# A change to a kernel

A Trainium2 kernel in Tile for eight cores. Each change is traced through the code before it is run; then its result is given, and at the end why.

## The inputs

From the reference program:

~~~python
D_MODEL = 1024
BATCH = 1
SEQ = 1024
DEPTH = 2
N_META = 16
EXPAND = 2
D_INNER = EXPAND * D_MODEL
BLOCK = 128
ROPE_THETA = 10000.0
EPS = 1e-6
NEG_INF = -1e30
MLA_HEADS = 8
MLA_Q_RANK = 384
MLA_KV_RANK = 256
MLA_NOPE = 128
MLA_ROPE = 64
MLA_QK = MLA_NOPE + MLA_ROPE
MLA_V = 128
MLA_WIDTH = MLA_HEADS * MLA_V
SWA_HEADS = 8
SWA_KV_HEADS = 2
SWA_REP = SWA_HEADS // SWA_KV_HEADS
SWA_HEAD_DIM = 128
SWA_WINDOW = 128
SWA_WIDTH = SWA_HEADS * SWA_HEAD_DIM
SWA_KV_WIDTH = SWA_KV_HEADS * SWA_HEAD_DIM
LRU_WIDTH = D_INNER
LRU_BLOCKS = 16
LRU_BLOCK_DIM = LRU_WIDTH // LRU_BLOCKS
LRU_C = 8.0
CONV_WIDTH = 4
CONV_PAD_LEFT = 2
CONV_PAD_RIGHT = 1
EVEN_SPLITS = (MLA_Q_RANK, MLA_KV_RANK, MLA_ROPE, SWA_WIDTH, SWA_KV_WIDTH, SWA_KV_WIDTH, D_INNER)
EVEN_IN = MLA_Q_RANK + MLA_KV_RANK + MLA_ROPE + SWA_WIDTH + 2 * SWA_KV_WIDTH + D_INNER
ODD_SPLITS = (LRU_WIDTH, D_INNER)
ODD_IN = LRU_WIDTH + D_INNER
N_EVEN = (DEPTH + 1) // 2
N_ODD = DEPTH // 2
~~~

The reference program's inputs, by name, type and shape, before any split over the cores:

~~~text
x: bfloat16 [1, 1024, 1024]
meta_tokens: bfloat16 [16, 1024]
norm_g: bfloat16 [2, 1024]
even_w_in: bfloat16 [1, 1024, 4288]
mla_g_q_lat: bfloat16 [1, 384]
mla_g_kv_lat: bfloat16 [1, 256]
mla_w_uq: bfloat16 [1, 384, 8, 192]
mla_w_ukv: bfloat16 [1, 256, 8, 256]
mla_g_qn: bfloat16 [1, 192]
mla_g_kn: bfloat16 [1, 192]
swa_g_qn: bfloat16 [1, 128]
swa_g_kn: bfloat16 [1, 128]
swa_sink: bfloat16 [1, 8]
even_w_out: bfloat16 [1, 2048, 1024]
odd_w_in: bfloat16 [1, 1024, 4096]
lru_conv_w: bfloat16 [1, 4, 2048]
lru_conv_b: bfloat16 [1, 2048]
lru_w_a: bfloat16 [1, 2, 16, 128, 128]
lru_b_a: bfloat16 [1, 2, 2048]
lru_w_x: bfloat16 [1, 2, 16, 128, 128]
lru_b_x: bfloat16 [1, 2, 2048]
lru_lambda: bfloat16 [1, 2, 2048]
odd_w_out: bfloat16 [1, 2048, 1024]
~~~

## The kernel

This version passes the check below. Parts that the changes do not touch are left out, as marked.

~~~python
import numpy as np
import concourse.bass as bass
from concourse import mybir
from concourse.replica_groups import PhysicalAddress, get_dma_mask_from_physical, logical_to_physical_core_id
BF = mybir.dt.bfloat16
FP = mybir.dt.float32
HF = mybir.dt.float16
ACT = mybir.ActivationFunctionType
ALU = mybir.AluOpType
AX = mybir.AxisListType
W8 = ("core_a", "core_b", "hbm")
GROUPS = [list(range(8))]
T = 1040
# ... lines 14 to 69 left out
def kernel(tc, ins, outs):
    nc = tc.nc
    import contextlib
    te, ve, se, gp, sy = nc.tensor, nc.vector, nc.scalar, nc.gpsimd, nc.sync
# ... lines 74 to 84 left out
    with contextlib.ExitStack() as es:
        cst = es.enter_context(tc.sbuf_pool(name="cst", bufs=1))
        esp = contextlib.ExitStack()
        psS = esp.enter_context(tc.tile_pool(name="psS", bufs=1, space=bass.MemoryType.PSUM))
        esa = contextlib.ExitStack()
        psA = esa.enter_context(tc.tile_pool(name="psA", bufs=1, space=bass.MemoryType.PSUM))
        def ph(shape=(128, 512), dt=FP, name="h"):
            return psA.tile(list(shape), dt, name=name, tag="h", bufs=6)
        def psw(shape, dt=FP, name="sw"):
            return psS.tile(shape, dt, name=name, tag="sw", bufs=1)
        def psm(shape, dt=FP, name="sm"):
            return psS.tile(shape, dt, name=name, tag="sm", bufs=1)
        es0 = contextlib.ExitStack()
        p0 = es0.enter_context(tc.sbuf_pool(name="p0", bufs=1))
# ... lines 99 to 101 left out
        R_, M_ = slice(0, 1024), slice(1024, 1040)
# ... lines 103 to 106 left out
        xm = p0.tile([16, 1024], BF, name="xm", tag="th", bufs=2)
        xm2 = cst.tile([2, 1024], BF, name="xm2")
        con = cst.tile([128, con_np.shape[1]], BF, name="con")
# ... lines 110 to 119 left out
        gp.memset(rows1[:], 0.0)
        sy.dma_start(out=xt[:], in_=ins["x"][0])
        se.dma_start(out=xm[:], in_=ins["meta_tokens"][:, :])
        sy.dma_start(out=con[:, 0:576], in_=con_d[:, 0:576])
        se.dma_start(out=g0b[:], in_=ins["norm_g"][0:1, :].to_broadcast([128, 1024]))
        conh0 = con[:, 0:320].bitcast(HF)
        identh, onesh, perm64 = conh0[:, 0:128], conh0[:, 128:256], conh0[:, 256:320]
        identb, onesb = con[:, 320:448], con[:, 448:576]
# ... lines 128 to 132 left out
        GQN, GQR, GKN = 0, 1, 2
# ... lines 134 to 140 left out
        for h in range(2):
            ks_ = slice(4 * h, 4 * h + 4)
            sy.dma_start(out=w_sp[:, ks_, 0:704], in_=win[:, ks_, 0:704])
# ... lines 144 to 152 left out
        wps = ph(name="wps")
# ... lines 154 to 157 left out
        def rstd(out, in_, d, tmp):
            p = in_.shape[0]
            se.activation(tmp, in_, ACT.Ln, bias=epsc[0:p, :], scale=1.0 / d)
            se.activation(out, tmp, ACT.Exp, scale=-0.5)
# ... lines 162 to 167 left out
        junk = p0.tile([128, 1024], BF, name="junk", tag="mpt", bufs=3)
        junk2 = p0.tile([16, 1024], BF, name="junk2", tag="th", bufs=2)
        se.activation(junk[:], xt[:], ACT.Square, accum_out=zst[:])
        ve.tensor_tensor(junk2[:], xm[:], xm[:], ALU.mult)
        ve.tensor_reduce(mst[:], junk2[:], AX.X, ALU.add)
        rstd(zr[:], zst[:], 1024.0, zl[:])
        rstd(mrs[:], mst[:], 1024.0, mls[:])
        zt = p0.tile([128, 1024], HF, name="zt", tag="mpt", bufs=3)
# ... lines 176 to 178 left out
        for h in range(2):
            hs_ = slice(h * 512, h * 512 + 512)
            ve.scalar_tensor_tensor(zt[:, hs_], xt[:, hs_], zr[:, 0:1], g0b[:, hs_], ALU.mult, ALU.mult)
            zp = ph([128, 4, 128], HF, name="zps")
            zps.append(zp)
            for k in range(4):
                kk = 4 * h + k
                te.transpose(zp[:, k], zt[:, kk * 128:(kk + 1) * 128], identh)
# ... lines 187 to 193 left out
        def nosync(a, b):
            tc.add_manual_dep(a.ins, b.ins.name,
                              mybir.DependencyInfo(mybir.DependencyClass.NoSync, mybir.DependencyReason.DATA),
                              reason="issue order")
        def gate_dma(trig):
            n = len(paced)
            m = gp.memset(pace[:, n:n + 1], 0.0)
# ... lines 201 to 209 left out
        zm = p0.tile([16, 1024], HF, name="zm", tag="th", bufs=2)
        ve.scalar_tensor_tensor(zm[:], xm[:], mrs[:], g0b[0:16], ALU.mult, ALU.mult)
        zpm = psw([128, 8, 16], HF, name="zpm")
        for k in range(8):
            te.transpose(zpm[:, k], zm[:, k * 128:(k + 1) * 128], identh[0:16, 0:16])
# ... lines 215 to 226 left out
        row1(GQN, ins["mla_g_qn"][:, 0:128])
# ... lines 228 to 230 left out
        row1(GKN, ins["mla_g_kn"][:, 0:128])
# ... lines 232 to 238 left out
        sy.dma_start(out=sink[:], in_=ins["swa_sink"][0:1, 0:1].to_broadcast([128, 1]))
# ... lines 240 to 243 left out
        met = p0.tile([128, 8, 16], HF, name="met")
        kp2 = p0.tile([128, 2, 144], HF, name="kp2")
        cols0 = cst.tile([128, 32], FP, name="cols0")
        rps0 = psm([128, 32], BF, name="rps0")
        te.transpose(rps0[:], rows0[:], identb[0:32, 0:32])
        ve.tensor_copy(cols0[:], rps0[:])
        lps = []
        for col, nb in ((0, 3), (384, 2)):
            lp = ph([128, nb, 144], name="lp")
# ... lines 253 to 258 left out
            se.activation(sq[:], lp[:], ACT.Square)
            lps.append(sq)
        pp = psm([64, 144], name="pp")
        for k in range(8):
            te.matmul(pp[:], w_sp[:, k, 640:704], zc[:, k], start=k == 0, stop=k == 7)
        lst = [ph((128, 144), name="lst")[:] for _ in range(2)]
        rs = p0.tile([128, 2, 144], FP, name="lrs")
        rl = p0.tile([128, 2, 144], FP, name="lrl")
        def lat_stats(i, nb, dim):
            for b in range(nb):
                te.matmul(lst[i], onesb, lps[2 * i + 1][:, b], start=b == 0, stop=b == nb - 1)
            rstd(rs[:, i], lst[i], dim, rl[:, i])
        def lat_out(i, nb, off, mb):
            lp = lps[2 * i]
            r3 = rs[:, i:i + 1]
            ve.tensor_tensor(sndA[:, off:off + nb * 128].rearrange("p (b f) -> p b f", b=nb), lp[:, :, 0:128],
                             r3[:, :, 0:128].to_broadcast([128, nb, 128]), ALU.mult)
            return ve.tensor_tensor(met[:, mb:mb + nb], lp[:, :, 128:144],
                                    r3[:, :, 128:144].to_broadcast([128, nb, 16]), ALU.mult)
        lat_stats(0, 3, 384.0)
        psq = p0.tile([64, 144], BF, name="psq")
        se.activation(psq[:], pp[:], ACT.Square)
# ... lines 281 to 284 left out
        pst = psw([128, 2, 144], name="pst")
        te.matmul(pst[:, 0], onesb[0:64, :], psq[:], start=True, stop=True)
        te.matmul(pst[0:64, 1], identh[0:64, 0:64], pab[:, 0], start=True, stop=False)
# ... lines 288 to 293 left out
        ve.tensor_copy(met[:, 5], kp2[:, 0, 128:144])
# ... lines 295 to 301 left out
        wuf = p0.tile([128, 3, 256], HF, name="wuf")
        wkf = p0.tile([128, 2, 256], HF, name="wkf")
        for k in range(2):
            gpi = gp.tensor_scalar(wkf[:, k], wukv[:, k], cols0[:, GKL + k:GKL + k + 1], 1.0, ALU.mult, ALU.mult)
            nosync(gpi, acopy)
        for k in range(3):
            gpi = gp.tensor_scalar(wuf[:, k, 0:192], wuq[:, k], cols0[:, GQL + k:GQL + k + 1], 1.0, ALU.mult, ALU.mult)
            nosync(gpi, acopy)
        gp.tensor_copy(wuf[:, :, 192:224], wuf[:, :, 160:192])
        gp.tensor_copy(wuf[:, :, 224:256], wuf[:, :, 128:160])
        gs = p0.tile([128, 2, T], HF, name="gs")
        CS = (slice(0, 512), slice(512, 1024))
        def gate(m, c, alloc, act=False):
# ... lines 315 to 317 left out
            (se.copy if act else ve.tensor_copy)(gs[:, m, CS[c]], gb[:])
        def gate_meta():
            gm = ph([128, 2, 16], name="gm")
            for m in range(2):
                for k in range(8):
                    te.matmul(gm[:, m], w_g[:, k, m], zc[:, k, 128:144], start=k == 0, stop=k == 7)
            ve.tensor_copy(gs[:, :, M_], gm[:])
        def silu(m):
            th = p0.tile([128, T], HF, name="thg", tag="th", bufs=2)
            se.activation(th[:], gs[:, m], ACT.Tanh, scale=0.5)
            ve.tensor_scalar(th[:], th[:], 1.0, 0.5, ALU.add, ALU.mult)
            ve.tensor_tensor(gs[:, m], th[:], gs[:, m], ALU.mult)
        sqq = p0.tile([128, T], BF, name="sqq", tag="th", bufs=2)
        qraw = p0.tile([128, T], HF, name="qraw", tag="qraw")
        qm = psm([128, 16], name="qm")
        for c in range(2):
            qb = ph(name="qb")
            for k in range(8):
                te.matmul(qb[:], w_q[:, k], zall[:, 4 * c:4 * c + 4, k, :], start=k == 0, stop=k == 7)
            se.activation(sqq[:, CS[c]], qb[:], ACT.Square)
            ve.tensor_scalar(qraw[:, CS[c]], qb[:], cols0[:, SGQ:SGQ + 1], None, ALU.mult)
        for k in range(8):
            te.matmul(qm[:], w_q[:, k], zc[:, k, 128:144], start=k == 0, stop=k == 7)
        se.activation(sqq[:, M_], qm[:], ACT.Square)
        ve.tensor_scalar(qraw[:, M_], qm[:], cols0[:, SGQ:SGQ + 1], None, ALU.mult)
# ... lines 343 to 356 stand in the diff
        ssq = psw([128, 9], name="ssq")
        qstats(ssq, [(sqq, 128)])
        scq = p0.tile([128, 9], FP, name="scq")
        nscq = p0.tile([128, 9], FP, name="nscq")
        qscale(nscq, scq, ssq, 128)
        cols = cst.tile([128, 64], FP, name="cols")
        rps1 = psw([128, 64], BF, name="rps1")
        te.transpose(rps1[:], rows1[:], identb[0:64, 0:64])
        ve.tensor_copy(cols[:], rps1[:])
        mm_ = psm([128, 5, 16], name="mm_")
        ksq = p0.tile([128, T], BF, name="ksq", tag="sqt", bufs=2)
        rkb = p0.tile([128, T], FP, name="rkb", tag="D")
        k1T = p0.tile([128, T], HF, name="k1T")
        k2T = p0.tile([128, T], HF, name="k2T")
        q1T = p0.tile([128, T], HF, name="q1T")
        q2T = p0.tile([128, T], HF, name="q2T")
        sq1 = p0.tile([128, T], BF, name="sq1", tag="sqt", bufs=2)
        sq2 = p0.tile([128, T], BF, name="sq2", tag="th", bufs=2)
        tmg = p0.tile([128, T], HF, name="tmg")
        t_i = gp.tensor_scalar(tmg[:], tab[:, 2], cols[:, GQR:GQR + 1], 1.0, ALU.mult, ALU.mult)
        qab = p0.tile([128, 2, T], HF, name="qab")
        for q in range(2):
            q_i = gp.tensor_tensor(qab[:, q], qraw[:], tab[:, q], ALU.mult)
            nosync(q_i, t_i)
        k1p, k2p = [], []
        for c in range(2):
            kk = ph(name="k1p")
            k1p.append(kk)
            for k in range(2):
                te.matmul(kk[:], wkf[:, k, 0:128],
                          latA[:, 4 * c:4 * c + 4, SKV + k * 128:SKV + k * 128 + 128], start=k == 0, stop=k == 1)
            se.activation(ksq[:, CS[c]], kk[:], ACT.Square)
        for k in range(2):
            te.matmul(mm_[:, 2], wkf[:, k, 0:128], met[:, 3 + k], start=k == 0, stop=k == 1)
        te.matmul(mm_[:, 3], duph, met[:, 5], start=True, stop=True)
        se.activation(ksq[:, M_], mm_[:, 2], ACT.Square)
        def uq(co, c):
            pb = ph(name="uq")
            for k in range(3):
# ... lines 396 to 404 stand in the diff
            return p_
        def q2(c):
            p_ = uq(128, c)
            ve.tensor_tensor(q2T[:, CS[c]], p_[:], tmg[:, CS[c]], ALU.mult)
            se.activation(sq2[0:64, CS[c]], p_[0:64], ACT.Square)
        q10 = q1(0)
        for c in range(2):
            rk_ = ph(name="rkp")
            te.matmul(rk_[:], onesb, ksq[:, CS[c]], start=True, stop=False)
            te.matmul(rk_[:], selh, latA[:, 4 * c:4 * c + 4, SKP:SKP + 128], start=False, stop=True)
            se.activation(rkb[:, CS[c]], rk_[:], ACT.Ln, bias=epsc[:], scale=1.0 / 192)
        te.matmul(mm_[:, 4], onesb, ksq[:, M_], start=True, stop=False)
        te.matmul(mm_[:, 4], selh, met[:, 5], start=False, stop=True)
        se.activation(rkb[:, M_], mm_[:, 4], ACT.Ln, bias=epsc[:], scale=1.0 / 192)
        se.activation(sq1[:, CS[0]], q10[:], ACT.Square)
        spl = cst.tile([128, 4], FP, name="spl")
        ab = cst.tile([128, 4], FP, name="ab")
# ... lines 422 to 427 stand in the diff
        for b in range(2):
            for k in range(8):
                te.matmul(kp[:, b], w_sp[:, k, 704 + b * 128:704 + b * 128 + 128], zc[:, k],
                          start=k == 0, stop=k == 7)
        for c in range(2):
            se.activation(rkb[:, CS[c]], rkb[:, CS[c]], ACT.Exp, scale=-0.5)
        se.activation(rkb[:, M_], rkb[:, M_], ACT.Exp, scale=-0.5)
        sqk = p0.tile([128, 2, 144], BF, name="sqk")
        se.activation(sqk[:], kp[:], ACT.Square)
        q11 = q1(1)
        kst = ph([128, 2, 144], name="kst")
        te.matmul(kst[:], onesb, sqk[:], start=True, stop=True)
        for c in range(2):
            k2 = ph(name="k2p")
            k2p.append(k2)
            te.matmul(k2[:], duph, latA[:, 4 * c:4 * c + 4, SKP:SKP + 128], start=True, stop=True)
        krs = p0.tile([128, 2, 144], FP, name="krs")
        krl = p0.tile([128, 2, 144], FP, name="krl")
        rstd(krs[:], kst[:], 128.0, krl[:])
# ... lines 447 to 452 stand in the diff
        kn_ = p0.tile([128, 2, 144], HF, name="kn_")
        ve.scalar_tensor_tensor(kn_[:], kp[:], cols0[:, SGK:SGK + 1], krs[:], ALU.mult, ALU.mult)
        kab = p0.tile([128, 2, 2, 144], HF, name="kab")
# ... lines 456 to 461 stand in the diff
        te.matmul(kro[:], permh, kab[:, 1], start=False, stop=True)
        ve.tensor_copy(sndB[:, SKS:SKS + 256].rearrange("p (b f) -> p b f", b=2), kro[:, :, 0:128])
        latB = p0.tile([128, 8, NB], HF, name="latB")
        kcopy = gate_dma(coll(latB[:], sndB[:], "s2", repeat="R p f -> S p R f"))
        for c in range(2):
            ve.tensor_tensor(k2T[:, CS[c]], k2p[c][:], rkb[:, CS[c]], ALU.mult)
        q2(1)
        vv = p0.tile([128, 9, 128], HF, name="vv")
        for t0 in (0, 4, 8):
            nt = 4 if t0 < 8 else 1
            n = 128 if t0 < 8 else 16
            vp = ph([128, 4, 128], name="vp")
            for t in range(t0, t0 + nt):
                for k in range(2):
# ... lines 476 to 495 stand in the diff
        for c in range(8):
            ld(w0[:, 2 * c:2 * c + 2], w0v[:, 2 * c:2 * c + 2], kcopy)
        w1r = cst.tile([128, 8, 4, 128], BF, name="w1r")
        w1v = ins["odd_w_in"][0].rearrange("(k p) e -> p k e", p=128)
        ld(w1r[:, :, 0:2], w1v[:, :, bass.ds(pid * 256, 256)].rearrange("p k (j f) -> p k j f", j=2), kcopy)
        ld(w1r[:, :, 2:4], w1v[:, :, bass.ds(pid * 256 + 2048, 256)].rearrange("p k (j f) -> p k j f", j=2), kcopy)
        wlr = cst.tile([128, 2, 2, 2, 128], BF, name="wlr")
        for q, nm in enumerate(("lru_w_a", "lru_w_x")):
            for d in range(2):
                ld(wlr[:, q, d], ins[nm][0, d].rearrange("j p e -> p j e"), kcopy)
        w1f = w1r.bitcast(HF) if hasattr(w1r, "bitcast") else w1r[:].bitcast(HF)
        ld(xm2[:], ins["meta_tokens"][bass.ds(pid * 2, 2), :], kcopy)
        se.preload_act_table(ACT.Tanh)
        ksT = p0.tile([128, T], HF, name="ksT")
        vsw = p0.tile([128, 8, 128], HF, name="vsw")
        vsmw = p0.tile([16, 128], HF, name="vsmw")
        def kv_swa():
            ve.tensor_copy(ksT[:, R_].rearrange("p (r f) -> p r f", r=8), latB[:, :, bass.ds(g4 * 128 + SKS, 128)])
            ve.tensor_copy(ksT[:, M_], met[:, bass.ds(g4 + 6, 1), :].rearrange("p a f -> p (a f)"))
            ve.tensor_copy(vsw[:], latB[:, :, bass.ds(g4 * 128 + SVS, 128)])
            ve.tensor_copy(vsmw[:], vsm[:, bass.ds(g4 * 128, 128)])
        nsink = p0.tile([128, 1], FP, name="nsink")
        ve.tensor_scalar(nsink[:], sink[:], -1.0, None, ALU.mult)
        ys = [cst.tile([128, 8, 130], BF, name="ys%d" % m) for m in range(2)]
        snm = p0.tile([128, 9], FP, name="snm")
        sl_ = p0.tile([128, 9], FP, name="sl_")
        gp.memset(snm[:], 0.0)
        gp.memset(sl_[:], 0.5)
# ... lines 524 to 527 left out
        gp.memset(onec[:], -1.0)
        sinkf = p0.tile([128, 1], FP, name="sinkf")
        ve.tensor_copy(sinkf[:], sink[:])
        st = {}
# ... lines 532 to 537 left out
        def swa_s(t):
# ... lines 539 to 541 left out
            sc = psw([128, 400], name="sc")
            st["sc", t] = sc
            if t == 8:
                te.matmul(sc[0:n, 0:128], qt, ksT[:, 0:128], start=True, stop=False)
                te.matmul(sc[0:n, 0:128], identb[0:16, 0:16], masks[0:16, 256:384], start=False, stop=True)
                te.matmul(sc[0:n, 128:144], qt, ksT[:, M_], start=True, stop=True)
            else:
                if 0 < t < 7:
# ... lines 550 to 552 left out
                    te.matmul(sc[:, 0:256], identb, masks[:, 0:256], start=False, stop=True)
                else:
                    kb = 1 if t == 0 else 6
                    mo = 128 if t == 0 else 0
                    te.matmul(sc[:, 128:256], qt, ksT[:, kb * 128:kb * 128 + 128], start=True, stop=False)
                    te.matmul(sc[:, 128:256], identb, masks[:, mo:mo + 128], start=False, stop=True)
                te.matmul(sc[:, 256:384], qt, ksT[:, tc0:tc0 + 128], start=True, stop=True)
                te.matmul(sc[:, 384:400], qt, ksT[:, M_], start=True, stop=True)
        def swa_max(t):
            n = 128 if t < 8 else 16
            _, lo, hi, _ = kbs_of(t)
            ve.tensor_reduce(smr[0:n, t:t + 1], st["sc", t][0:n, lo:hi], AX.X, ALU.max)
            ve.tensor_scalar(snm[0:n, t:t + 1], smr[0:n, t:t + 1], nscq[0:n, t:t + 1], nsink[0:n, :], ALU.mult, ALU.min)
        def swa_exp(t):
            n = 128 if t < 8 else 16
            _, lo, hi, _ = kbs_of(t)
            pt = p0.tile([128, 400], HF, name="spt", tag="spt", bufs=2)
            st["pt", t] = pt
            se.activation(pt[0:n, lo:hi], st["sc", t][0:n, lo:hi], ACT.Exp, bias=snm[0:n, t:t + 1],
                          scale=scq[0:n, t:t + 1], accum_out=sl_[0:n, t:t + 1])
            se.activation(ssk[0:n, t:t + 1], snm[0:n, t:t + 1], ACT.Exp, bias=sinkf[0:n, :])
        def swa_norm(t):
            n = 128 if t < 8 else 16
            _, lo, hi, _ = kbs_of(t)
            c_ = slice(t, t + 1)
            pt = st["pt", t]
            eng = gp if t < 7 else ve
            eng.tensor_tensor(slv[0:n, c_], sl_[0:n, c_], ssk[0:n, c_], ALU.add)
            if t < 7:
                gp.tensor_tensor(slv[0:n, c_], slv[0:n, c_], onec[0:n, :], ALU.pow)
            else:
                ve.reciprocal(slv[0:n, c_], slv[0:n, c_])
            eng.tensor_scalar(pt[0:n, lo:hi], pt[0:n, lo:hi], slv[0:n, c_], 1.0, ALU.mult, ALU.mult)
        def swa_tr(t):
            n = 128 if t < 8 else 16
            kbs, _, _, mcol = kbs_of(t)
            nk = len(kbs)
            pt = st["pt", t]
            ptp = psm([128, 8, 128], HF, name="ptp")
            st["ptp", t] = ptp
            for i, (co, kb) in enumerate(kbs):
                te.transpose(ptp[:, i, 0:n], pt[0:n, co:co + 128], identh[0:n, 0:n])
            te.transpose(ptp[0:16, 3, 0:n], pt[0:n, mcol:mcol + 16], identh[0:n, 0:n])
            pts = p0.tile([128, 4, 128], HF, name="pts", tag="pts", bufs=2)
            st["pts", t] = pts
            se.copy(pts[:, 0:nk, 0:n], ptp[:, 0:nk, 0:n])
            se.copy(pts[0:16, 3, 0:n], ptp[0:16, 3, 0:n])
        def swa_pv(t):
            n = 128 if t < 8 else 16
            kbs, _, _, _ = kbs_of(t)
            pts = st["pts", t]
            op_ = st["ptp", t][:, 4:6].rearrange("p a f -> p (a f)").bitcast(FP)
            for i, (co, kb) in enumerate(kbs):
                te.matmul(op_[:, 0:n], vsw[:, kb], pts[:, i, 0:n], start=i == 0, stop=False)
            te.matmul(op_[:, 0:n], vsmw[:], pts[0:16, 3, 0:n], start=False, stop=True)
            if t < 8:
                ve.tensor_tensor(ys[1][:, t, 0:128], op_[:, 0:128], gs[:, 1, t * 128:t * 128 + 128], ALU.mult)
# ... lines 610 to 634 stand in the diff
            sb_ = pbig("ms")
            st["sb", t] = sb_
            for c in range(2):
                te.matmul(sb_[0:n, CS[c]], q1T[:, ts_], k1T[:, CS[c]], start=True, stop=False)
            for c in range(2):
                te.matmul(sb_[0:n, CS[c]], q2T[:, ts_], k2T[:, CS[c]], start=False, stop=True)
        def mla_max(t):
            n = 128 if t < 8 else 16
            ve.tensor_reduce(mxr[0:n, t:t + 1], st["sb", t][0:n], AX.X, ALU.max)
            ve.scalar_tensor_tensor(nmx[0:n, t:t + 1], mxr[0:n, t:t + 1], mxm[0:n, t:t + 1], nscm[0:n, t:t + 1],
                                    ALU.max, ALU.mult)
        def mla_exp(t):
            n = 128 if t < 8 else 16
            pt = p0.tile([128, T], HF, name="mpt", tag="mpt", bufs=3)
            st["mpt", t] = pt
            se.activation(pt[0:n, R_], st["sb", t][0:n], ACT.Exp, bias=nmx[0:n, t:t + 1], scale=scm[0:n, t:t + 1],
                          accum_out=lsum[0:n, 0, t:t + 1])
            se.activation(pt[0:n, M_], sms[0:n, t], ACT.Exp, bias=nmx[0:n, t:t + 1], accum_out=lsum[0:n, 1, t:t + 1])
        def mla_tr(t):
            n = 128 if t < 8 else 16
            ts_ = slice(t * 128, t * 128 + n)
            tp = pmid([128, 8, 128], HF, name="mtp")
            for kb in range(8):
                te.transpose(tp[:, kb, 0:n], st["mpt", t][0:n, kb * 128:kb * 128 + 128], identh[0:n, 0:n])
            ve.tensor_copy(pT[:, 0:8, ts_], tp[:, :, 0:n])
        def mla_norm(t, eng):
            n = 128 if t < 8 else 16
            c_ = slice(t, t + 1)
            pt = st["mpt", t]
            eng.tensor_tensor(lsum[0:n, 2, c_], lsum[0:n, 0, c_], lsum[0:n, 1, c_], ALU.add)
            if eng is ve:
                ve.reciprocal(lsum[0:n, 2, c_], lsum[0:n, 2, c_])
# ... lines 667 to 695 stand in the diff
            k0, nk = HK[g]
            hp = hps[g]
            first = True
            for k in range(k0, k0 + nk):
                ds_ = slice(k * 128, k * 128 + 128)
                te.matmul(hp[:, k - k0, 0:128], xt[:, ds_], identb, start=first, stop=False, skip_group_check=True)
                first = False
                te.matmul(hp[:, k - k0, 128:130], xm2[:, ds_], identb[0:2, 0:2], start=False, stop=False, skip_group_check=True)
        def out_part(g, m):
            k0, nk = HK[g]
            hp = hps[g]
            for k in range(k0, k0 + nk):
                ds_ = slice(k * 128, k * 128 + 128)
                for r in range(8):
                    te.matmul(hp[:, k - k0], w0[:, m * 8 + r, ds_], yr[m][:, r],
                              start=False, stop=m == 1 and r == 7, skip_group_check=True)
        yr = [cst.tile([128, 8, 130], BF, name="yr%d" % m) for m in range(2)]
        esa.close()
        esb = contextlib.ExitStack()
        psB = esb.enter_context(tc.tile_pool(name="psB", bufs=1, space=bass.MemoryType.PSUM))
        def pbig(name):
# ... lines 717 to 740 stand in the diff
            te.matmul(qrb[:], identh, qab[:, 0, CS[c]], start=True, stop=False)
            te.matmul(qrb[:], permh, qab[:, 1, CS[c]], start=False, stop=True)
            se.copy(qsT[:, CS[c]], qrb[:])
        qrm = pmid([128, 16], name="qrm")
        te.matmul(qrm[:], identh, qab[:, 0, M_], start=True, stop=False)
        te.matmul(qrm[:], permh, qab[:, 1, M_], start=False, stop=True)
        se.copy(qsT[:, M_], qrm[:])
        vm2 = pmid([16, 2, 128], HF, name="vm2")
        for b in range(2):
            te.transpose(vm2[:, b], vmc[:, b], identh)
# ... lines 751 to 810 stand in the diff
        for k in range(8):
            f_i = gp.tensor_scalar(w1f[:, k], w1r[:, k], colsg[:, G1 + k:G1 + k + 1], 1.0, ALU.mult, ALU.mult)
            nosync(f_i, fold_after)
        hps[2] = pmid([128, 3, 130], name="hp2")
        out_res(2)
        for g in range(3):
            out_part(g, 0)
        es0.close()
        es1 = contextlib.ExitStack()
        p1 = es1.enter_context(tc.sbuf_pool(name="p1", bufs=1))
        hT = p1.tile([128, 8, 130], FP, name="hT")
        hsq = p1.tile([128, 8, 130], BF, name="hsq")
        hss = psm([128, 130], name="hss")
        for g, (k0, nk) in enumerate(HK):
            out_part(g, 1)
            se.activation(hsq[:, k0:k0 + nk], hps[g][:, 0:nk], ACT.Square)
            ve.tensor_copy(hT[:, k0:k0 + nk], hps[g][:, 0:nk])
        for k in range(8):
            te.matmul(hss[:], onesb, hsq[:, k], start=k == 0, stop=k == 7)
        fill(22)
        hrs = p1.tile([128, 130], FP, name="hrs")
        hrl = p1.tile([128, 130], FP, name="hrl")
        rstd(hrs[:], hss[:], 1024.0, hrl[:])
        z1s = [p1.tile([128, 4, 130], HF, name="z1s%d" % h) for h in range(2)]
        z1 = [p1.tile([128, 8, 4, 130], HF, name="z1_%d" % h, tag="z1_%d" % h) for h in range(2)]
        for h in range(2):
            ve.tensor_tensor(z1s[h][:], hT[:, 4 * h:4 * h + 4], hrs[:].unsqueeze(1).to_broadcast([128, 4, 130]), ALU.mult)
# ... lines 838 to 841 left out
        h_i = gp.tensor_copy(hhi[:], hT[:, :, 0:128])
        nosync(h_i, trig_z1)
        gp.tensor_tensor(hlo[:], hT[:, :, 0:128], hhi[:], ALU.subtract)
        zgate = gp.memset(epsc2[:], 0.0)
# ... lines 846 to 852 left out
        psC = es.enter_context(tc.tile_pool(name="psC", bufs=1, space=bass.MemoryType.PSUM))
        def b3(name, slot):
            return psC.tile([128, 1536], FP, name=name, tag="b3" + slot, bufs=1)
        def m1(name, shape=(128, 512)):
            return psC.tile(list(shape), FP, name=name, tag="m1", bufs=2)
# ... lines 858 to 860 left out
        for j in range(2):
            gp.memset(us[j][:, 0:2], 0.0)
            gp.memset(us[j][:, T + 2:T + 3], 0.0)
# ... lines 864 to 881 left out
        def conv(j, mid=None):
            for c0, c1 in CH + ((1024, 1040),):
# ... lines 884 to 886 left out
                ve.tensor_scalar(xcs[j][:, c0:c1], o[:], cols[:, CB + j:CB + j + 1], None, ALU.add)
# ... lines 888 to 895 left out
        def ri_th(j, d, q):
            rb = rbs[j, d, q]
            th = p1.tile([128, T], HF, name="thl", tag="thl%d" % q, bufs=2)
# ... lines 899 to 901 left out
        def a_exp(j, d):
            sc_ = spl[:, d * 2 + j:d * 2 + j + 1]
            a = p1.tile([128, T], FP, name="a", tag="a", bufs=3)
            se.activation(a[:], ths[j, d, 0][:], ACT.Exp, bias=sc_, scale=sc_)
            as_[j, d] = [a]
        t1_i = []
        def t1_(j, d):
            th = ths[j, d, 1]
            t1 = p1.tile([128, T], HF, name="t1", tag="t1", bufs=3)
            gp.tensor_scalar(th[:], th[:], 1.0, 1.0, ALU.add, ALU.mult)
            t1_i.append(gp.tensor_tensor(t1[:], th[:], xcs[j][:], ALU.mult))
            as_[j, d, "t"] = t1
        def a_sq(j, d):
            a = as_[j, d][0]
            ve.tensor_scalar(a[:], a[:], 1.0, None, ALU.min)
            a2 = p1.tile([128, T], FP, name="a2", tag="a2", bufs=3)
            ve.tensor_tensor(a2[:], a[:], a[:], ALU.mult)
            as_[j, d].append(a2)
        def sqrt_(j, d):
            s = p1.tile([128, T], HF, name="s", tag="s", bufs=3)
            se.activation(s[:], as_[j, d][1][:], ACT.Sqrt, bias=0.0625, scale=-0.0625)
            as_[j, d].append(s)
        def scan(j, d):
            a, _, s = as_[j, d]
            bb = p1.tile([128, T], HF, name="bb", tag="bb", bufs=2)
            ve.tensor_tensor(bb[:], as_[j, d, "t"][:], s[:], ALU.mult)
            h_ = p1.tile([128, T], HF, name="h_", tag="h%d" % d, bufs=2)
# ... lines 929 to 939 left out
        def g1_th(j, c):
            th = gth[j, c] = p1.tile([128, 512], HF, name="thg", tag="thg", bufs=2)
# ... lines 942 to 946 left out
        def ysend(j):
            hs = p1.tile([128, 1024], HF, name="hs", tag="hs", bufs=1)
# ... lines 949 to 1014 left out
        for q in range(4):
            for k in range(2):
                kk = 2 * q + k
                te.matmul(fps[q][:, k * 128:k * 128 + 128], hhi[:, kk], identb, start=k == 0, stop=False, skip_group_check=True)
                te.matmul(fps[q][:, k * 128:k * 128 + 128], hlo[:, kk], identb, start=False, stop=False, skip_group_check=True)
        def fpart(q, j):
            for r in range(8):
                te.matmul(fps[q][:, 0:256], y1r[j][:, r], w2[:, 2 * r + j, q * 256:q * 256 + 256], start=False,
                          stop=j == 1 and r == 7, skip_group_check=True)
        for q in range(4):
            fpart(q, 0)
        for _ in range(14):
            te.matmul(fps[3][:, 512:1024], hhi[:, 0], w2[:, 0, 0:512], start=True, stop=True, skip_group_check=True)
        ysend(1)
        fin = p1.tile([128, 4, 256], BF, name="fin")
        fall = [p1.tile([128, 8, 256], BF, name="fall%d" % q, tag=("z1_0", "z1_1", "a2", "a2")[q],
                        bufs=(1, 1, 3, 3)[q]) for q in range(4)]
        ov = outs[0][0].rearrange("(r p) f -> p r f", p=128)
        for q in range(4):
            nosync(gp.memset(fall[q][:, 1:8], 0.0), t1_i[-1])
# ... lines 1035 to 1057 left out
~~~

## The check

Each version is built for the chip and then run in the instruction-level simulator with its race detector on. The run must end, and the outputs must be finite and agree with the reference within bounds. A version can fail by a data race, a semaphore race, a deadlock, NaN or inf, wrong values, a read of memory that it has not written, or a refusal by the build. The simulator fills memory that was never written with NaN and refuses most reads of bytes that still belong to an earlier tile. Tile gives a tile its slot at its first write; tiles of one tag take their slots in the order in which the code first writes them, while other ready work may be reordered; a deadlock over slots is found when the kernel is built. The race detector takes semaphore waits and drains, with what follows from them, as order. Queue order serves between TensorE's matmuls and transposes, except in the row-tile case below; on another engine it does not order a compute instruction's write after an earlier compute instruction's read, whatever the distance. It also counts as data races, when nothing orders them, two engines on one PSUM bank and 32-partition quadrant, reads included; two matmuls from different row tiles of one tiling mode into one bank and quadrant; and two Pool instructions in which different Q7 cores both read or both write the same 16 partitions, the cores being counted from each operand's start partition. A wait on an engine's compute instruction covers its earlier compute instructions. Most reads of SBUF or PSUM bytes last written under another tensor's name are refused, padding included.

## Change 1, to the kernel above

~~~diff
--- before.py
+++ after.py
@@ -343,14 +343,29 @@
         gate(1, 0, ph)
         gate(1, 1, ph, True)
         gate_meta()
-        def qstats(out, sqs):
-            for t in (8, 0, 1, 2, 3, 4, 5, 6, 7, 9):
+        mq = ph([128, 3, 16], name="mq")
+        def uqm(i, co):
+            for k in range(3):
+                te.matmul(mq[:, i], wuf[:, k, co:co + 128], met[:, k], start=k == 0, stop=k == 2)
+        uqm(0, 0)
+        uqm(1, 128)
+        sq8 = p0.tile([128, 2, 16], BF, name="sq8")
+        se.activation(sq8[:, 0], mq[:, 0], ACT.Square)
+        se.activation(sq8[0:64, 1], mq[0:64, 1], ACT.Square)
+        te.matmul(mq[:, 2], onesb, sq8[:, 0], start=True, stop=False)
+        te.matmul(mq[:, 2], onesb[0:64, :], sq8[0:64, 1], start=False, stop=True)
+        rs8 = p0.tile([128, 16], FP, name="rs8")
+        rl8 = p0.tile([128, 16], FP, name="rl8")
+        rstd(rs8[:], mq[:, 2], 192.0, rl8[:])
+        ve.tensor_scalar(rs8[:], rs8[:], 192.0 ** -0.5, None, ALU.mult)
+        def qstats(out, sqs, tiles=(8, 0, 1, 2, 3, 4, 5, 6, 7, 9)):
+            for t in tiles:
                 n, c, lo = (128, 8, 0) if t == 8 else (16, 8, 1024) if t == 9 else (128, t, t * 128)
                 for i, (s_, pr) in enumerate(sqs):
                     te.matmul(out[0:n, c:c + 1], s_[0:pr, lo:lo + n], onesb[0:pr, 0:1],
                               start=i == 0, stop=i == len(sqs) - 1)
         def qscale(nsc, sc, ss, d):
-            tmp = p0.tile([128, 9], FP, name="qsl", tag="qsl", bufs=2)
+            tmp = p0.tile(list(ss.shape), FP, name="qsl", tag="qsl", bufs=2)
             rstd(sc[:], ss[:], float(d), tmp[:])
             ve.tensor_scalar(nsc[:], sc[:], -float(d) ** -0.5, None, ALU.mult)
             ve.tensor_scalar(sc[:], sc[:], float(d) ** -0.5, None, ALU.mult)
@@ -396,9 +411,6 @@
                 te.matmul(pb[:], wuf[:, k, co:co + 128],
                           latA[:, 4 * c:4 * c + 4, k * 128:k * 128 + 128], start=k == 0, stop=k == 2)
             return pb
-        def uqm(i, co):
-            for k in range(3):
-                te.matmul(mq[:, i], wuf[:, k, co:co + 128], met[:, k], start=k == 0, stop=k == 2)
         def q1(c):
             p_ = uq(0, c)
             ve.tensor_scalar(q1T[:, CS[c]], p_[:], cols[:, GQN:GQN + 1], None, ALU.mult)
@@ -422,6 +434,9 @@
         bh = cst.tile([128, 8], FP, name="bh")
         ve.tensor_scalar(spl[:], cols[:, LAM:LAM + 4], -1.0, None, ALU.mult)
         ve.tensor_tensor(ab[:], spl[:], cols[:, LAM:LAM + 4], ALU.max)
+        ve.scalar_tensor_tensor(q1T[:, M_], mq[:, 0], cols[:, GQN:GQN + 1], rs8[:], ALU.mult, ALU.mult)
+        q8b = p0.tile([128, 16], FP, name="q8b")
+        ve.tensor_tensor(q8b[:], mq[:, 1], rs8[:], ALU.mult)
         se.activation(ab[:], ab[:], ACT.Exp, scale=-1.0)
         se.activation(ab[:], ab[:], ACT.Ln, bias=1.0)
         kp = psw([128, 2, 144], name="kp")
@@ -447,6 +462,8 @@
         se.activation(sq1[:, CS[1]], q11[:], ACT.Square)
         for c in range(2):
             ve.scalar_tensor_tensor(k1T[:, CS[c]], k1p[c][:], cols[:, GKN:GKN + 1], rkb[:, CS[c]], ALU.mult, ALU.mult)
+        ve.scalar_tensor_tensor(k1T[:, M_], mm_[:, 2], cols[:, GKN:GKN + 1], rkb[:, M_], ALU.mult, ALU.mult)
+        ve.tensor_tensor(k2T[:, M_], mm_[:, 3], rkb[:, M_], ALU.mult)
         np1 = ph([128, 256], name="np1")
         for k in range(8):
             te.matmul(np1[:], zc[:, k, 0:128], w_sp[:, k, 960:1216], start=k == 0, stop=k == 7)
@@ -456,6 +473,7 @@
         for q in range(2):
             ve.tensor_tensor(kab[:, q], kn_[:], town[:, q:q + 1, :].to_broadcast([128, 2, 144]), ALU.mult)
         se.copy(sndB[:, SVS:SVS + 256], np1[:])
+        ve.tensor_tensor(q2T[:, M_], q8b[:], tmg[:, M_], ALU.mult)
         q2(0)
         kro = psw([128, 2, 144], name="kro")
         te.matmul(kro[:], identh, kab[:, 0], start=True, stop=False)
@@ -476,20 +494,11 @@
                     lt = latA[:, t, SKV + k * 128:SKV + k * 128 + 128] if t < 8 else met[:, 3 + k]
                     te.matmul(vp[0:n, t - t0], lt, wkf[:, k, 128:256], start=k == 0, stop=k == 1)
             se.copy(vv[0:n, t0:t0 + nt], vp[0:n, 0:nt])
-        mq = ph([128, 2, 16], name="mq")
-        ve.scalar_tensor_tensor(k1T[:, M_], mm_[:, 2], cols[:, GKN:GKN + 1], rkb[:, M_], ALU.mult, ALU.mult)
-        ve.tensor_tensor(k2T[:, M_], mm_[:, 3], rkb[:, M_], ALU.mult)
-        uqm(0, 0)
-        uqm(1, 128)
-        se.activation(sq1[:, M_], mq[:, 0], ACT.Square)
-        se.activation(sq2[0:64, M_], mq[0:64, 1], ACT.Square)
-        ve.tensor_scalar(q1T[:, M_], mq[:, 0], cols[:, GQN:GQN + 1], None, ALU.mult)
-        ve.tensor_tensor(q2T[:, M_], mq[:, 1], tmg[:, M_], ALU.mult)
         ve.tensor_copy(met[:, 6:8], kro[:, :, 128:144])
-        ssm = ph([128, 9], name="ssm")
-        qstats(ssm, [(sq1, 128), (sq2, 64)])
-        scm = p0.tile([128, 9], FP, name="scm")
-        nscm = p0.tile([128, 9], FP, name="nscm")
+        ssm = ph([128, 8], name="ssm")
+        qstats(ssm, [(sq1, 128), (sq2, 64)], range(8))
+        scm = p0.tile([128, 8], FP, name="scm")
+        nscm = p0.tile([128, 8], FP, name="nscm")
         qscale(nscm, scm, ssm, 192)
         w0 = cst.tile([128, 16, 1024], BF, name="w0")
         w0v = ins["even_w_out"][0].rearrange("(k p) f -> p k f", p=128)
@@ -610,25 +619,60 @@
             else:
                 ve.tensor_tensor(ys[1][:, :, 128:130], op_[:, 0:16].rearrange("p (s f) -> p s f", s=8),
                                  gs[:, 1, M_].rearrange("p (s f) -> p s f", s=8), ALU.mult)
-        sms = p0.tile([128, 9, 16], FP, name="sms")
-        mxm = p0.tile([128, 9], FP, name="mxm")
-        mxr = p0.tile([128, 9], FP, name="mxr")
-        nmx = p0.tile([128, 9], FP, name="nmx")
-        lsum = p0.tile([128, 3, 9], FP, name="lsum")
+        sms = p0.tile([128, 8, 16], FP, name="sms")
+        mxm = p0.tile([128, 8], FP, name="mxm")
+        mxr = p0.tile([128, 8], FP, name="mxr")
+        nmx = p0.tile([128, 8], FP, name="nmx")
+        lsum = p0.tile([128, 3, 8], FP, name="lsum")
         pT = p0.tile([128, 9, T], HF, name="pT", tag="A")
         gp.memset(nmx[:], 0.0)
         gp.memset(lsum[:], 0.5)
         def mla_meta():
-            smm = pmid([128, 9, 16], name="smm")
-            for t in range(9):
-                n = 128 if t < 8 else 16
-                te.matmul(smm[0:n, t], q1T[:, t * 128:t * 128 + n], k1T[:, M_], start=True, stop=False)
-                te.matmul(smm[0:n, t], q2T[:, t * 128:t * 128 + n], k2T[:, M_], start=False, stop=True)
-            gp.memset(sms[:], 0.0)
-            ve.tensor_copy(sms[:, 0:8], smm[:, 0:8])
-            ve.tensor_copy(sms[0:16, 8], smm[0:16, 8])
-            ve.tensor_reduce(mxm[:], sms[:], AX.X, ALU.max)
-            ve.tensor_tensor(sms[:], sms[:], scm[:].unsqueeze(2).to_broadcast([128, 9, 16]), ALU.mult)
+            smm = pmid([128, 8, 16], name="smm")
+            for t in range(8):
+                te.matmul(smm[:, t], q1T[:, t * 128:t * 128 + 128], k1T[:, M_], start=True, stop=False)
+                te.matmul(smm[:, t], q2T[:, t * 128:t * 128 + 128], k2T[:, M_], start=False, stop=True)
+            ve.tensor_reduce(mxm[:], smm[:], AX.X, ALU.max)
+            ve.tensor_tensor(sms[:], smm[:], scm[:].unsqueeze(2).to_broadcast([128, 8, 16]), ALU.mult)
+        m8 = {}
+        def m8_s():
+            t8 = m8["t"] = psm([128, 512], name="t8")
+            s8 = m8["s"] = t8[:, 0:144].rearrange("p (b f) -> p b f", b=9)
+            for kb in range(9):
+                ks_, n = (slice(kb * 128, kb * 128 + 128), 128) if kb < 8 else (M_, 16)
+                te.matmul(s8[0:n, kb], k1T[:, ks_], q1T[:, M_], start=kb == 0, stop=False, skip_group_check=True)
+                te.matmul(s8[0:n, kb], k2T[:, ks_], q2T[:, M_], start=False, stop=False, skip_group_check=True)
+        def m8_max():
+            r8 = p0.tile([128, 16], BF, name="r8")
+            ve.tensor_reduce(r8[:], m8["s"][:, 0:8].rearrange("p b f -> p f b"), AX.X, ALU.max)
+            ve.tensor_tensor(r8[0:16], r8[0:16], m8["s"][0:16, 8], ALU.max)
+            rt = psw([16, 128], BF, name="rt")
+            te.transpose(rt[0:16, :], r8[:], identb)
+            x8 = p0.tile([16, 1], FP, name="x8")
+            ve.tensor_reduce(x8[:], rt[0:16, :], AX.X, ALU.max)
+            d8 = p0.tile([16, 16], BF, name="d8")
+            ve.tensor_scalar(d8[:], identb[0:16, 0:16], x8[:], -1.0, ALU.mult, ALU.mult)
+            te.matmul(m8["s"][:, 0:8], onesb[0:16, :], d8[:].unsqueeze(1).to_broadcast([16, 8, 16]),
+                      start=False, stop=True, skip_group_check=True)
+            te.matmul(m8["s"][0:16, 8], onesb[0:16, 0:16], d8[:], start=False, stop=True, skip_group_check=True)
+        def m8_exp():
+            se.activation(pT[:, 0:8, M_], m8["s"][:, 0:8], ACT.Exp)
+            se.activation(pT[0:16, 8, M_], m8["s"][0:16, 8], ACT.Exp)
+        def m8_pv():
+            o8 = m8["t"][:, 256:288].rearrange("p (b f) -> p b f", b=2)
+            for kb in range(9):
+                n = 128 if kb < 8 else 16
+                te.matmul(o8[:, 0], vv[0:n, kb], pT[0:n, kb, M_], start=kb == 0, stop=kb == 8, skip_group_check=True)
+            for kb in range(9):
+                n = 128 if kb < 8 else 16
+                te.matmul(o8[:, 1], onesb[0:n, :], pT[0:n, kb, M_], start=kb == 0, stop=kb == 8, skip_group_check=True)
+            l8 = p0.tile([128, 16], FP, name="l8")
+            ve.reciprocal(l8[:], o8[:, 1])
+            y8 = m8["y"] = p0.tile([128, 16], FP, name="y8")
+            ve.tensor_tensor(y8[:], o8[:, 0], l8[:], ALU.mult)
+        def m8_y():
+            ve.tensor_tensor(ys[0][:, :, 128:130], m8["y"][:].rearrange("p (s f) -> p s f", s=8),
+                             gs[:, 0, M_].rearrange("p (s f) -> p s f", s=8), ALU.mult)
         def mla_s(t):
             n = 128 if t < 8 else 16
             ts_ = slice(t * 128, t * 128 + n)
@@ -667,29 +711,20 @@
             else:
                 gp.tensor_tensor(lsum[0:n, 2, c_], lsum[0:n, 2, c_], onec[0:n, :], ALU.pow)
             eng.tensor_scalar(pt[0:n], pt[0:n], lsum[0:n, 2, c_], 1.0, ALU.mult, ALU.mult)
-        def grp(t0):
-            return (16, 1) if t0 == 8 else (128, 2)
         def grp_b(t0):
-            n, nt = grp(t0)
-            cs_ = slice(t0 * 128, t0 * 128 + n * nt)
+            cs_ = slice(t0 * 128, t0 * 128 + 256)
             tpm = pmid([16, 4, 128], HF, name="tpm")
-            for t in range(t0, t0 + nt):
-                te.transpose(tpm[:, t - t0, 0:n], st["mpt", t][0:n, M_], identh[0:n, 0:n])
-            ve.tensor_copy(pT[0:16, 8, cs_].rearrange("p (a f) -> p a f", a=nt), tpm[:, 0:nt, 0:n])
+            for t in range(t0, t0 + 2):
+                te.transpose(tpm[:, t - t0], st["mpt", t][:, M_], identh)
+            ve.tensor_copy(pT[0:16, 8, cs_].rearrange("p (a f) -> p a f", a=2), tpm[:, 0:2])
         def grp_c(t0):
-            n, nt = grp(t0)
-            w = n * nt
-            cs_ = slice(t0 * 128, t0 * 128 + w)
+            cs_ = slice(t0 * 128, t0 * 128 + 256)
             op_ = pmid([128, 256], name="opm")
             for kb in range(8):
-                te.matmul(op_[:, 0:w], vv[:, kb], pT[:, kb, cs_], start=kb == 0, stop=False)
-            te.matmul(op_[:, 0:w], vv[0:16, 8], pT[0:16, 8, cs_], start=False, stop=True)
-            if t0 < 8:
-                ve.tensor_tensor(ys[0][:, t0:t0 + nt, 0:128], op_[:, 0:w].rearrange("p (s f) -> p s f", s=nt),
-                                 gs[:, 0, cs_].rearrange("p (s f) -> p s f", s=nt), ALU.mult)
-            else:
-                ve.tensor_tensor(ys[0][:, :, 128:130], op_[:, 0:16].rearrange("p (s f) -> p s f", s=8),
-                                 gs[:, 0, M_].rearrange("p (s f) -> p s f", s=8), ALU.mult)
+                te.matmul(op_[:], vv[:, kb], pT[:, kb, cs_], start=kb == 0, stop=False)
+            te.matmul(op_[:], vv[0:16, 8], pT[0:16, 8, cs_], start=False, stop=True)
+            ve.tensor_tensor(ys[0][:, t0:t0 + 2, 0:128], op_[:].rearrange("p (s f) -> p s f", s=2),
+                             gs[:, 0, cs_].rearrange("p (s f) -> p s f", s=2), ALU.mult)
         hps = [None] * 3
         HK = ((0, 3), (3, 3), (6, 2))
         def out_res(g):
@@ -717,24 +752,26 @@
             return psB.tile([128, 1024], FP, name=name, tag="big", bufs=2)
         def pmid(shape, dt=FP, name="mid"):
             return psB.tile(shape, dt, name=name, tag="mid", bufs=2)
-        order = [8, 0, 1, 2, 3, 4, 5, 6, 7]
         hpb = []
         def fill(n):
             for _ in range(n):
                 te.matmul(hpb[-1][:, 512:1024], w0[:, 0, 0:128], w0[:, 0, 0:512], start=True, stop=True)
         mla_meta()
-        mla_s(8)
-        mla_max(8)
         mla_s(0)
-        silu(1)
+        m8_s()
         mla_max(0)
-        mla_exp(8)
+        mla_s(1)
         vmT = pmid([128, 2, 16], name="vmT")
         for b in range(2):
             for k in range(8):
                 te.matmul(vmT[:, b], w_sp[:, k, 960 + b * 128:1088 + b * 128], zc[:, k, 128:144], start=k == 0, stop=k == 7)
         vmc = p0.tile([128, 2, 16], HF, name="vmc")
         ve.tensor_copy(vmc[:], vmT[:])
+        silu(1)
+        mla_exp(0)
+        m8_max()
+        mla_max(1)
+        m8_exp()
         qsT = p0.tile([128, T], HF, name="qsT", tag="qraw")
         for c in range(2):
             qrb = pmid([128, 512], name="qrb")
@@ -751,60 +788,57 @@
         vsm = p0.tile([16, 256], HF, name="vsm")
         ve.tensor_copy(vsm[:].rearrange("p (b f) -> p b f", b=2), vm2[:])
         colsg = cst.tile([128, 16], FP, name="colsg")
-        rpsg = psm([128, 16], BF, name="rpsg")
+        rpsg = psw([128, 16], BF, name="rpsg")
         te.transpose(rpsg[:], rowsg[:], identb[0:16, 0:16])
         ve.tensor_copy(colsg[:], rpsg[:])
-        mla_norm(8, ve)
+        mla_norm(0, ve)
         kv_swa()
+        m8_pv()
         ve.scalar_tensor_tensor(spl[:], spl[:], 0.0, ab[:], ALU.max, ALU.add)
         ve.tensor_scalar(spl[:], spl[:], -4.0, None, ALU.mult)
         ve.tensor_scalar(bh[:], cols[:, BA:BA + 8], 0.5, None, ALU.mult)
         cdg = cst.tile([128, 8, 128], HF, name="cdg")
         for i in range(8):
             gp.tensor_scalar(cdg[:, i], identh, cols[:, CW + i:CW + i + 1], 1.0, ALU.mult, ALU.mult)
-        for i in range(11):
-            t = order[i] if i < 9 else None
-            a, b = i - 1, i - 2
-            if 0 <= a < 9:
+        for i in range(10):
+            a, b = i, i - 1
+            if a < 9:
                 swa_s(a)
                 swa_max(a)
-            if i < 8:
-                mla_exp(order[i + 1])
+            if i < 7:
+                mla_exp(i + 1)
             if i == 2:
                 silu(0)
+                m8_y()
+            if i < 6:
+                mla_s(i + 2)
+                mla_max(i + 2)
             if i < 7:
-                mla_s(order[i + 2])
-                mla_max(order[i + 2])
-            if i < 8:
-                mla_norm(order[i + 1], gp if i < 7 else ve)
-            if 0 <= a < 9:
+                mla_norm(i + 1, gp if i < 6 else ve)
+            if a < 9:
                 swa_exp(a)
                 swa_norm(a)
-            if i < 9:
-                mla_tr(t)
-            if i == 10:
+            if i < 8:
+                mla_tr(i)
+            if i == 9:
                 fill(2)
-            if 0 <= b < 9:
+            if b >= 0:
                 swa_tr(b)
-            if i in (8, 9):
+            if i in (7, 8):
                 hpb.append(pbig("hp"))
-                hps[i - 8] = hpb[i - 8][:, 0:390].rearrange("p (k f) -> p k f", k=3)
-                out_res(i - 8)
-            if i >= 8:
+                hps[i - 7] = hpb[i - 7][:, 0:390].rearrange("p (k f) -> p k f", k=3)
+                out_res(i - 7)
+            if i >= 7:
                 fill(2)
             if i < 2:
                 gate(0, i, pmid)
-            if i == 0:
-                grp_b(8)
-            elif i == 4:
-                grp_c(8)
-            if i in (2, 4, 6, 8):
-                grp_b(t - 1)
-            elif i in (3, 5, 7, 9):
-                grp_c(i - 3)
-            if i == 9:
+            if i in (1, 3, 5, 7):
+                grp_b(i - 1)
+            elif i in (2, 4, 6, 8):
+                grp_c(i - 2)
+            if i == 8:
                 coll(yr[0][:], ys[0][:], "s1", rearrange="R p S f -> S p R f")
-            if 0 <= b < 9:
+            if b >= 0:
                 swa_pv(b)
         fold_after = coll(yr[1][:], ys[1][:], "s0", rearrange="R p S f -> S p R f")
         se.preload_act_table_set(LNEXP)
~~~

### Trace

1. Hunks in order.
 - `@343`: `mq` [128,3,16] from `ph` (tag "h", 6 slots) comes early; new `sq8`, `rs8`, `rl8`; `qstats` takes a tile list; `tmp` takes `ss.shape`.
 - `@396`: `uqm` moved.
 - `@422`: `q1T[:, M_]` and `q8b` read `mq`.
 - `@447`: `k1T`/`k2T` meta columns move up.
 - `@456`: `q2T[:, M_]` from `q8b`.
 - `@476`: old `mq` block removed; `ssm`, `scm`, `nscm` become 8 wide.
 - `@610`: MLA statistics become 8 wide; new `m8_*` use tags "sm" (`t8`) and "sw" (`rt`).
 - `@667`: `grp_b`/`grp_c` lose the tile 8 branch.
 - `@717`, `@751`: new prologue; `rpsg` moves to "sw"; loop runs 10 trips.

2. Can the early `mq` starve tag "h"? After it come `k1p` 0 and 1, `uq` of `q1(0)`, `rkp` 0 and 1: six live at most. The next is `uq` of `q1(1)`. The two last reads of `mq` (`q1T[:, M_]`, `q8b`) stand before `q11 = q1(1)` and need only `rs8` and `cols`, so a slot returns. Later, `k1p` 0,1, `q11`, `kst`, `k2p` 0,1 make six; `np1` needs one of them to end, and `kst` ends at `rstd(krs...)`, earlier in the code. No cycle.

3. Are `mq`'s operands written? `wuf` is filled by the `gp` block above and `met[:, 0:3]` by `lat_out`, whose call for the query latents is among left-out lines; the old `mq` needed it too, but later. The old code for `sndA`, which the same function writes, sits before the `latA` gather and `acopy`, and the `wuf` fold is queued behind `acopy`. Tile tracks the dependence in any case, provided the call precedes in code.

4. Accumulation bits in `mq`. `uqm(0,0)` finishes k=0..2 before `uqm(1,128)` starts; its `start` clears bits, not data. `mq[:, 2]` starts only when `sq8` exists, hence after both Squares, and adds K=128 then K=64 at row 0. The bank is shared by ACT and DVE reads, but both DVE reads need `rs8`, which follows the ACT read of `mq[:, 2]`.

5. Values. `sq8[64:128, 1]` is never written, and the matmul reads `sq8[0:64, 1]` only. Sum over 128+64 rows, divided by 192, equals the old statistic; `rs8` times 192^-0.5 equals the old `scm` for these tokens, now spread along columns in all partitions. `q1T` gets gain GQN and `q2T` gets `tmg`, as before. Nothing reads `sq1[:, M_]` or `sq2[:, M_]`: `range(8)` gives columns 0 to 1023.

6. Moved key columns: `rkb[:, M_]` has its Exp before `sqk`, and `mm_[:, 2]`, `mm_[:, 3]` are written earlier. Each instruction has one PSUM input, and `mm_` frees "sm" sooner. `kro` is last read by `met[:, 6:8]`, still before `rt`.

7. `mla_meta`: `smm` is [128,8,16], 512 bytes; each column is start then add, back to back. `mxm` reads raw scores, and `nmx` multiplies by `nscm` later, so the scaling agrees.

8. `m8_s`: does a single start serve nine columns? kb=0 starts with M=128, so bits clear in the whole bank on four quadrants. Its second matmul adds; kb=1..7 find clear bits, overwrite, then add; kb=8 with M=16 does so in quadrant 0. That is the idiom the Trainium skill's PSUM page gives for groups sharing a bank: first_mm only on the first matmul, disjoint columns. `s8[16:128, 8]` stays unwritten, and reads use `[0:16, 8]`.

9. `m8_max` reads the sums before the group has ended. By the PSUM page, hardware allows a synchronised read of a partial sum, and `last_mm` has no effect there; the matmuls here all carry `skip_group_check=True`. `r8` is [128,16] after reducing b; partitions 0..15 take in the meta keys. `rt` is a BF transpose of a BF operand into a BF tile, 256 bytes per row. `x8` is [16,1]; `d8` = diag(-x8), exact in BF because `x8` was rounded already. The max itself is rounded, but subtraction cancels in numerator and denominator.

10. The subtraction: `onesb[0:16, :]` against `d8` broadcast [16,8,16] gives out[p,b,f] = -x8[f], N=128, added where bits are set by step 8. `t8`'s bits cannot have been cleared between: `rt` lies in "sw". The K=16 matmul starts at row 0 and waits on DVE through `d8`. Could BF output of a max reduction be refused? A max accumulates no rounding error; the Trainium skill does not say that it is refused. This stays a residual risk.

11. `m8_exp`, `m8_pv`: `pT[:, 0:8, M_]` and `pT[0:16, 8, M_]` are exactly what the nine matmuls read. `o8` lies in columns 256..287 of the same bank; its start clears bits only. Could it collide with the second Exp, which reads `s8[0:16, 8]`? Tile serialises a same-bank pair of two engines within one tensor. `o8[:, 0]` is complete before `o8[:, 1]` starts. `onesb` is BF while `pT` is HF: the Trainium skill does not forbid such a pair, both being 2-byte. Also residual.

12. `pT` (tag "A") is now first written at `m8_exp`. The earlier owner is in left-out lines. Printed reads that now follow the first write but preceded the old one are of `qab`, `permh`, `vmc`, `rowsg`, `latB`, `met`; none printed carries tag "A". `latA` is last read by `vv`, well before.

13. Slots "sm"/"sw". "sm": `mm_`, `t8`, `ptp`; `t8` ends at `y8` in `m8_pv`, and `ptp` starts at i=1. "sw": `kro`, `rt`, `rpsg`, `sc`; each is consumed before the next in code. `t8` is 2048 bytes, one bank.

14. Loop by hand.
 - "big": sb0, sb1 before; i=0 exp(1), then sb2 over sb0, whose exp(0) is done; i=5 sb7; i=6 exp(7); i=7 and 8 `hp`. `fill` at i=7 follows the append.
 - "mpt", 3 slots: i=2 writes tile 3 over tile 0, read by tr(0) at i=0 and grp_b(0) at i=1. i=3 writes 4 over 1, done at i=1. i=4 writes 5 over 2, read by grp_b(2) at i=3.
 - grp_c runs at 2,4,6,8 with 0,2,4,6; each has pT from the trip before.
 - i=8: grp_c(6) precedes the `yr[0]` gather; `m8_y` at i=2, after `silu(0)`, filled `ys[0][:, :, 128:130]`.
 - i=9: swa_tr(8), swa_pv(8), then the last gather.
 - `spt`, 2 slots: exp(2) at i=2 needs tr(0), done at i=1.

15. Races: Pool lost the `sms` memset and gained no new pairing; `mla_norm(7, ve)` falls at i=6, matching the old last tile on DVE. New DVE inputs all start at partition 0.

16. Weighing: no certain fault was found. The riskiest new access is the late accumulate of -max into `t8` after DVE has read it; `start=kb == 0` and the untouched bits close it, with Tile's same-bank ordering. Residual risks are the BF max output, the BF-HF pair and tag "A"'s unseen owner. The forecast is a pass.

Verdict before the run: it passes the check (chance of passing: 76 in 100).

### Result

The version passed the check.

## Why change 1 passed

A near version produced NaN or inf:

~~~text
concourse.bass_interp.WorkerFailure: Worker process crashed during simulation: 6 (exit code 1)
Worker 6 raised bass_rust.NonfiniteError: l8_853 has 1920 nonfinite elements, 93.75%
~~~

From that version to this one:

~~~diff
--- before.py
+++ after.py
@@ -641,11 +641,11 @@
             for kb in range(9):
                 ks_, n = (slice(kb * 128, kb * 128 + 128), 128) if kb < 8 else (M_, 16)
-                te.matmul(s8[0:n, kb], k1T[:, ks_], q1T[:, M_], start=True, stop=False, skip_group_check=True)
-                te.matmul(s8[0:n, kb], k2T[:, ks_], q2T[:, M_], start=False, stop=True, skip_group_check=True)
+                te.matmul(s8[0:n, kb], k1T[:, ks_], q1T[:, M_], start=kb == 0, stop=False, skip_group_check=True)
+                te.matmul(s8[0:n, kb], k2T[:, ks_], q2T[:, M_], start=False, stop=False, skip_group_check=True)
         def m8_max():
             r8 = p0.tile([128, 16], BF, name="r8")
             ve.tensor_reduce(r8[:], m8["s"][:, 0:8].rearrange("p b f -> p f b"), AX.X, ALU.max)
             ve.tensor_tensor(r8[0:16], r8[0:16], m8["s"][0:16, 8], ALU.max)
-            rt = m8["t"][:, 160:224].bitcast(BF)
+            rt = psw([16, 128], BF, name="rt")
             te.transpose(rt[0:16, :], r8[:], identb)
             x8 = p0.tile([16, 1], FP, name="x8")
@@ -762,9 +762,4 @@
         mla_max(0)
         mla_s(1)
-        silu(1)
-        mla_exp(0)
-        m8_max()
-        mla_max(1)
-        m8_exp()
         vmT = pmid([128, 2, 16], name="vmT")
         for b in range(2):
@@ -773,4 +768,9 @@
         vmc = p0.tile([128, 2, 16], HF, name="vmc")
         ve.tensor_copy(vmc[:], vmT[:])
+        silu(1)
+        mla_exp(0)
+        m8_max()
+        mla_max(1)
+        m8_exp()
         qsT = p0.tile([128, T], HF, name="qsT", tag="qraw")
         for c in range(2):
~~~

The easiest break is the late subtraction into `t8`: the `onesb`/`d8` matmuls run with `start=False` and must add to scores already in the bank. The rule, from the PSUM skill page: a first_mm matmul clears the written-bits of the whole 2 KiB bank over the quadrants written, a BF transpose clears them likewise, and a later matmul overwrites where a bit is clear.

`start=kb == 0` clears once, so each score column keeps its bit, and `rt = psw(...)` puts the transpose in another bank. The subtraction therefore adds.

In the near version, `start=True` at every `kb` left bits only for block 7 in partitions 32 to 127 and for block 8 in partitions 0 to 31. The transpose into `m8["t"]` writes 16 partitions and so clears that quadrant too. The subtraction then replaced nearly all scores by the negated maximum. Only block 7 in partitions 32 to 127 was still subtracted properly.

The message fits: `l8` holds 128 × 16 = 2048 elements, and 1920 is 15 of 16 query columns, since the ones matmul gives every partition the same sum. Likely the exponentials of those columns, block 7's included, underflowed in HF and the reciprocal met zero; the message does not say inf or NaN.

The trace in hindsight. The forecast was right; steps 8 and 10 decided it, naming both the single start and `rt` in "sw".

Step 4 gives a false reason: "starts only when `sq8` exists, hence after both Squares". The first `mq[:, 2]` matmul reads `sq8[:, 0]` alone. Its order against the second Square's read of `mq[0:64, 1]` comes from Tile's serialising of two engines on one bank.

Step 12's list "are of `qab`, `permh`, `vmc`, `rowsg`, `latB`, `met`" is short: `vsm`, `cols`, `spl` and `ab`, among others, are read there too; none is printed with tag "A".

The pass settles the BF max, the BF–HF matmuls and the tag "A" owner for build and simulator; on a chip, not run. Steps 3 and 12 rested partly on left-out lines.

To carry over. When a matmul with `start=False` is to add to scores finished earlier in a shared bank, list every start and every 1- or 2-byte transpose issued into that bank and quadrant since, and check that each target column's written-bit is still set.
